# Layer-1 query splitting: the per-tile high/low splits in `heads_T` and `queries_split` are merged into one split over both token tiles

A Trainium2 kernel in Tile, reviewed for correctness before it was run.

## The reference

~~~python
import math
import jax, jax.numpy as jnp
from jax import lax
import numpy as np
D_MODEL = 2048
BATCH = 1
SEQ = 256
DEPTH = 2
GRID_W = 64
HEAD_DIM = 128
N_MIX_HEADS = 12
N_KV_HEADS = 4
N_MEM_HEADS = 4
N_MEM = 256
NA_WIN_H = 8
NA_WIN_W = 16
Q_BLOCK = 128
D_FF = 4 * D_MODEL
ROPE_THETA = 10000.0
EPS = 1e-6
N_MIXERS = 2
N_A_LAYERS = (DEPTH + 1) // N_MIXERS
N_B_LAYERS = DEPTH // N_MIXERS
MIX_WIDTH = N_MIX_HEADS * HEAD_DIM
KV_WIDTH = N_KV_HEADS * HEAD_DIM
MEM_WIDTH = N_MEM_HEADS * HEAD_DIM
A_IN_WIDTH = 3 * MIX_WIDTH + MEM_WIDTH
B_IN_WIDTH = MIX_WIDTH + 2 * KV_WIDTH + MEM_WIDTH
CAT_WIDTH = MIX_WIDTH + MEM_WIDTH
kernel_name = "hybrid_natten_axialgqa_encoder"
def rms_norm(x, g):
    xf = x.astype(jnp.float32)
    y = xf * lax.rsqrt(jnp.mean(xf * xf, axis=-1, keepdims=True) + EPS)
    return (y * g.astype(jnp.float32)).astype(x.dtype)
def split_heads(t, n_heads):
    return t.reshape(t.shape[0], t.shape[1], n_heads, HEAD_DIM)
def _rotate(x, ang):
    x1, x2 = jnp.split(x, 2, axis=-1)
    c, s = jnp.cos(ang), jnp.sin(ang)
    return jnp.concatenate([x1 * c - x2 * s, x2 * c + x1 * s], axis=-1)
def axial_rope(x):
    S = x.shape[1]
    t = jnp.arange(S)
    row = (t // GRID_W).astype(jnp.float32)
    col = (t % GRID_W).astype(jnp.float32)
    half = HEAD_DIM // 2
    inv_freq = jnp.power(jnp.float32(ROPE_THETA),
                         -jnp.arange(0, half, 2, dtype=jnp.float32) / half)
    ang_r = (row[:, None] * inv_freq)[:, None, :]
    ang_c = (col[:, None] * inv_freq)[:, None, :]
    xf = x.astype(jnp.float32)
    out = jnp.concatenate([_rotate(xf[..., :half], ang_r),
                           _rotate(xf[..., half:], ang_c)], axis=-1)
    return out.astype(x.dtype)
def neighbourhood_attention(q, k, v, rpb):
    B, S, H, dh = q.shape
    rows = S // GRID_W
    kh = min(NA_WIN_H, rows)
    qg = q.reshape(B, rows, GRID_W, H, dh)
    kg = k.reshape(B, rows, GRID_W, H, dh)
    vg = v.reshape(B, rows, GRID_W, H, dh)
    cols = jnp.arange(GRID_W)
    c0 = jnp.clip(cols - NA_WIN_W // 2, 0, GRID_W - NA_WIN_W)
    col_mask = (cols[None, :] >= c0[:, None]) & (cols[None, :] < c0[:, None] + NA_WIN_W)
    dc_idx = jnp.clip(cols[None, :] - cols[:, None] + NA_WIN_W - 1, 0, 2 * NA_WIN_W - 2)
    scale = HEAD_DIM ** -0.5
    def one_row(r):
        r0 = jnp.clip(r - kh // 2, 0, rows - kh)
        q_r = lax.dynamic_index_in_dim(qg, r, axis=1, keepdims=False)
        k_r = lax.dynamic_slice_in_dim(kg, r0, kh, axis=1)
        v_r = lax.dynamic_slice_in_dim(vg, r0, kh, axis=1)
        dr_idx = r0 + jnp.arange(kh) - r + NA_WIN_H - 1
        bias = rpb[:, dr_idx][:, :, dc_idx]
        bias = bias.transpose(0, 2, 1, 3).astype(jnp.float32)
        s = jnp.einsum('bchd,bikhd->bhcik', q_r, k_r).astype(jnp.float32) * scale + bias[None]
        s = jnp.where(col_mask[None, None, :, None, :], s, -jnp.inf)
        p = jax.nn.softmax(s.reshape(B, H, GRID_W, kh * GRID_W), axis=-1)
        p = p.reshape(B, H, GRID_W, kh, GRID_W).astype(v.dtype)
        return jnp.einsum('bhcik,bikhd->bchd', p, v_r)
    out = lax.map(one_row, jnp.arange(rows))
    return out.transpose(1, 0, 2, 3, 4).reshape(B, S, H * dh)
def gqa_block_attention(q, k, v):
    B, S, H, dh = q.shape
    kvh = k.shape[2]
    g = H // kvh
    nb = S // Q_BLOCK
    qb = q.reshape(B, nb, Q_BLOCK, kvh, g, dh).transpose(1, 0, 3, 4, 2, 5)
    scale = HEAD_DIM ** -0.5
    def one_block(q_blk):
        s = jnp.einsum('bkgqd,bskd->bkgqs', q_blk, k).astype(jnp.float32) * scale
        p = jax.nn.softmax(s, axis=-1).astype(v.dtype)
        return jnp.einsum('bkgqs,bskd->bqkgd', p, v)
    out = lax.map(one_block, qb)
    return out.transpose(1, 0, 2, 3, 4, 5).reshape(B, S, H * dh)
def memory_attention(qm, km, vm):
    B, S, h, dh = qm.shape
    s = jnp.einsum('bshd,bmhd->bhsm', qm, km).astype(jnp.float32) * (HEAD_DIM ** -0.5)
    p = jax.nn.softmax(s, axis=-1).astype(vm.dtype)
    return jnp.einsum('bhsm,bmhd->bshd', p, vm).reshape(B, S, h * dh)
def setup_inputs(seed: int = 0) -> dict:
    key = jax.random.key(seed)
    ks = jax.random.split(key, 16)
    f32 = jnp.float32
    def dense(k, shape, fan_in):
        return jax.random.normal(k, shape, f32) * (fan_in ** -0.5)
    def gain(k, shape):
        return 1.0 + 0.02 * jax.random.normal(k, shape, f32)
    return {
        "x": jax.random.normal(ks[0], (BATCH, SEQ, D_MODEL), f32),
        "mem": jax.random.normal(ks[1], (BATCH, N_MEM, D_MODEL), f32),
        "mem_norm": gain(ks[2], (D_MODEL,)),
        "attn_norm": gain(ks[3], (DEPTH, D_MODEL)),
        "mlp_norm": gain(ks[4], (DEPTH, D_MODEL)),
        "a_w_in": dense(ks[5], (N_A_LAYERS, D_MODEL, A_IN_WIDTH), D_MODEL),
        "a_rpb": 0.1 * jax.random.normal(ks[6], (N_A_LAYERS, N_MIX_HEADS, 2 * NA_WIN_H - 1, 2 * NA_WIN_W - 1), f32),
        "b_w_in": dense(ks[7], (N_B_LAYERS, D_MODEL, B_IN_WIDTH), D_MODEL),
        "b_q_norm": gain(ks[8], (N_B_LAYERS, HEAD_DIM)),
        "b_k_norm": gain(ks[9], (N_B_LAYERS, HEAD_DIM)),
        "w_mem_kv": dense(ks[10], (DEPTH, D_MODEL, 2 * MEM_WIDTH), D_MODEL),
        "w_o": dense(ks[11], (DEPTH, CAT_WIDTH, D_MODEL), CAT_WIDTH),
        "w_up": dense(ks[12], (DEPTH, D_MODEL, D_FF), D_MODEL),
        "w_down": dense(ks[13], (DEPTH, D_FF, D_MODEL), D_FF),
        "final_norm": gain(ks[14], (D_MODEL,)),
    }
def reference(x, mem, mem_norm, attn_norm, mlp_norm, a_w_in, a_rpb, b_w_in, b_q_norm,
              b_k_norm, w_mem_kv, w_o, w_up, w_down, final_norm):
    m = rms_norm(mem, mem_norm)
    h = x
    for i in range(DEPTH):
        n = rms_norm(h, attn_norm[i])
        j = i // N_MIXERS
        if i % N_MIXERS == 0:
            z = n @ a_w_in[j]
            q, k, v, qm = jnp.split(z, [MIX_WIDTH, 2 * MIX_WIDTH, 3 * MIX_WIDTH], axis=-1)
            mix = neighbourhood_attention(split_heads(q, N_MIX_HEADS), split_heads(k, N_MIX_HEADS),
                                          split_heads(v, N_MIX_HEADS), a_rpb[j])
        else:
            z = n @ b_w_in[j]
            q, k, v, qm = jnp.split(z, [MIX_WIDTH, MIX_WIDTH + KV_WIDTH, MIX_WIDTH + 2 * KV_WIDTH], axis=-1)
            q = axial_rope(rms_norm(split_heads(q, N_MIX_HEADS), b_q_norm[j]))
            k = axial_rope(rms_norm(split_heads(k, N_KV_HEADS), b_k_norm[j]))
            mix = gqa_block_attention(q, k, split_heads(v, N_KV_HEADS))
        km, vm = jnp.split(m @ w_mem_kv[i], 2, axis=-1)
        cross = memory_attention(split_heads(qm, N_MEM_HEADS), split_heads(km, N_MEM_HEADS),
                                 split_heads(vm, N_MEM_HEADS))
        h = h + jnp.concatenate([mix, cross], axis=-1) @ w_o[i]
        n = rms_norm(h, mlp_norm[i])
        h = h + jnp.square(jax.nn.relu(n @ w_up[i])) @ w_down[i]
    return rms_norm(h, final_norm)
_drawn_inputs = setup_inputs
def setup_inputs(seed=0):
    import zlib
    import numpy as np
    out = dict(_drawn_inputs(seed))
    spreads = {}
    factors = {'mem_norm': 8.0,
     'attn_norm': 7.34,
     'a_rpb': 3.061,
     'b_q_norm': 8.0,
     'b_k_norm': 8.0,
     'final_norm': 2.789}
    for name, (base, spread) in spreads.items():
        noise = np.random.default_rng([zlib.crc32(name.encode()), seed]).standard_normal(out[name].shape)
        drawn = base * np.exp(spread * noise) if base else spread * noise
        out[name] = __import__('jax').numpy.asarray(drawn.astype(out[name].dtype))
    for name, factor in factors.items():
        out[name] = (out[name] * factor).astype(out[name].dtype)
    return out
~~~

## The kernel before

This version passed the check below.

Parts that the change does not touch are left out, as marked.

~~~python
import math
from contextlib import ExitStack, nullcontext
import numpy as np
import concourse.bass as bass
import concourse.tile as tile
from concourse import mybir
from concourse._compat import with_exitstack
F32 = mybir.dt.float32
F32R = mybir.dt.float32r
BF16 = mybir.dt.bfloat16
AF = mybir.ActivationFunctionType
ALU = mybir.AluOpType
AX = mybir.AxisListType
P = 128
D = 2048
SEQ = 256
NT = SEQ // P
KT = D // P
DFF = 8192
HD = 128
NH = 12
NKV = 4
NMH = 4
GRID_W = 64
WIN_H, WIN_W = 8, 16
ROWS = SEQ // GRID_W
THETA = 10000.0
EPS = 1e-6
SCALE = HD**-0.5
CH = 2048
HALF = CH // 2
FIRST_CHUNKS = 3
UPS = DFF // P
LEAD = 4
RUNS = ((1, 2), *((0, 4), (1, 4)) * 7, (0, 2))
STEPPED = [sum(n for x, n in RUNS if x == q) for q in range(2)]
REST = (2, 0, 1, 3)
GUARDS = 2, 3
CROSSED = (3, 0)
CROSSED_NB = 2
CROSSED_AT = 192
VALUES_CROSSED = 0
VALUES_ORDER = 0, 1, 2, 6, 3, 7, 4, 5
VALUES_AT = 192
COMBINED_AT = 1, 3
MOVING_AT = 192
LAST_AT = 128
WIDE_AT = 480
WIDE = 192
AHEAD = 48
LAID_APART = False, True
LAST_COPY_AT = 0
U_AT = 64
STILL_AT = 64
ENTRY_AT = 192
LONGER = {"hi": 128, "lo": 128}
COPY_AT = 448
FINAL = (512, 768), (768, 1536)
XT_AT = 15
MEM_AT = 6, 6, 7, 7, 8, 8, 9, 9
Z_AT = 64, 224
Z_LONGER = 96, 416
MASKED = -1e30
C_COS = 0
C_SIN = C_COS + NT * HD
C_QN = C_SIN + NT * HD
C_KN = C_QN + HD
C_END = C_KN + HD
XW = KT * SEQ
GAINS = 5 * KT
G_MEM, G_A0, G_A1, G_M0, G_M1 = range(5)
NEAR = 160
STEP = SEQ - NEAR
# ... lines 74 to 129 left out
def encoder_kernel(ctx: ExitStack, tc: tile.TileContext, t: dict, out: bass.AP):
    nc = tc.nc
    pools = {}
    def opened(name, side="left", space=None, bufs=1):
        kw = {"space": space} if space else {}
        manager = tc.tile_pool(name=name, bufs=bufs, side=side, reuse_waits="tile", **kw)
# ... lines 136 to 150 left out
    def open_ring():
        at.ring = opened("ring")
        at.cat = opened("cat")
        for pool in (at.ring, at.cat):
            pool.tile([P, 64], F32, tag="pad", name="pad")
# ... lines 156 to 160 left out
    first = const.tile([P, GAINS + NT * D], F32, name="first")
    gains, mem0 = first[:, :GAINS], first[:, GAINS:]
    h = mem0.rearrange("p (a b) -> p a b", a=NT)
    raws = [at.ring.tile([P, CH], F32, tag="raw", bufs=3, name=f"raw{c}") for c in range(FIRST_CHUNKS)]
# ... lines 165 to 175 left out
    for c, src in ((FIRST_CHUNKS, t["w_km0"][3]), (FIRST_CHUNKS + 1, t["w_vm0"][0])):
        soon[c] = at.work.tile([P, CH], F32, tag="l4", name="raw_l4")
        for part in (slice(0, HALF), slice(HALF, CH)) if c == FIRST_CHUNKS else (slice(0, CH),):
            nc.sync.dma_start(soon[c][:, part], src[:, part])
    ident = const.tile([P, P], F32, name="ident")
    ones = const.tile([P, P], F32, name="ones")
    nc.gpsimd.memset(ones, 1.0)
    mhalf = const.tile([P, 8], F32, name="mhalf")
    nc.gpsimd.memset(mhalf, -0.5)
    warm = const.tile([P, 1], F32, name="warm")
    nc.scalar.activation(warm, mhalf[:, :1], AF.Exp)
    idle = at.att.tile([P, P], F32, tag="att", bufs=at.banks, name="idle")
# ... lines 188 to 196 left out
    def halves_of(w):
# ... lines 198 to 206 left out
        def prep(hf):
            if hf == 0:
# ... lines 209 to 211 left out
                else:
                    tiles["raw"] = at.ring.tile([P, CH], F32, tag="raw", bufs=3, name="raw")
# ... lines 214 to 284 left out
    def new_half(kind):
        s = slice(STILL_AT // 4, STILL_AT // 4 + HALF) if kind == "S" else slice(0, HALF)
        return tuple(at.ring.tile([P, HALF + n], F32R, tag=x, bufs=4, name=x)[:, s] for x, n in LONGER.items())
    def entered_half(src):
        hi = at.ring.tile([P, HALF + LONGER["hi"]], F32R, tag="hi", bufs=4, name="hi")[:, STILL_AT // 4 :][:, :HALF]
        lo = Entered(at.ring.tile([P, HALF + LONGER["lo"]], F32R, tag="lo", bufs=4, name="lo"))
        split_entered(hi, lo, src)
        return hi, lo
    def split_entered(hi, lo, src):
        first = nc.scalar.activation(hi, src, AF.Copy)
        for dst, s in ((lo.first, slice(0, P)), (lo.rest, slice(P, HALF))):
            last = nc.vector.tensor_tensor(dst, src[:, s], hi[:, s].bitcast(F32), op=ALU.subtract)
        return first, last
    pin = tc.keep_in_program_order
# ... lines 299 to 341 left out
    def begin():
        box["memT"] = at.cat.tile([P, KT, 512], F32R, tag="cat", name="memT")
# ... lines 344 to 389 left out
    def add_s(src, acts, done, place=None):
        def start(w):
            if place != 1:
                box["ps_s"] = at.acc.tile([P, 512], F32, tag="acc", name="ps_s")
# ... lines 394 to 399 left out
    def add_ms(blocks, acts, order, banks=None):
        ps = {}
        for n, (b, c) in enumerate(order):
            begins = all(o[0] != b for o in order[:n])
            def start(w, b=b, begins=begins):
                if begins:
                    both = two_banks("ps_m") if banks else None
                    ps[b] = [both[:, i] if banks else at.acc.tile([P, 512], F32, tag="acc", name="ps_m")
# ... lines 408 to 414 left out
    def rstd_of(ss, n, name):
        w = ss.shape[-1]
        v = small.tile([P, w], F32, tag="rs_v", name=f"{name}_v")
        nc.vector.tensor_scalar(v, ss, 1.0 / n, EPS, op0=ALU.mult, op1=ALU.add)
        r = small.tile([P, w], F32, tag="rs_r", name=f"{name}_r")
        nc.gpsimd.tensor_tensor(r, v, mhalf[:, :w], op=ALU.pow)
        return r
    def transposed(dst, src, ks, which):
        for a in range(0, len(ks), 2):
            pt = at.att.tile([P, 2, SEQ], F32, tag="att", bufs=at.banks, name="pt_n")
            for b, k in enumerate(ks[a : a + 2]):
                for i in range(NT):
                    nc.tensor.transpose(pt[:, b, i * P : (i + 1) * P], src(i, k), ident)
            for b, k in enumerate(ks[a : a + 2]):
                last = split_pair(dst, pt[:, b, :], which, k)
        return last
    def split_pair(dst, src, which, k, by_quarters=False):
        g = gain(which, k)
        hi, lo = dst[:, k, :SEQ], dst[:, k, SEQ:]
        if by_quarters:
            hi, lo = (x.rearrange("p (a j) -> p a j", j=32) for x in (hi, lo))
            src = src.rearrange("p t a j -> p (t a) j")
        first = nc.scalar.activation(hi, src, AF.Copy, scale=g)
        return first, nc.vector.scalar_tensor_tensor(lo, src, g, hi.bitcast(F32), op0=ALU.mult, op1=ALU.subtract)
    def along_free(r, res):
        blocks = at.work.tile([P, 4, NT, 32], F32, tag="sc", bufs=3, name="r_t")
        nc.vector.transpose(blocks.rearrange("p b t j -> p t b j"),
                            r[:, :, None, None].to_broadcast([P, NT, 4, 32]))
        raw = res.rearrange("p (t a j) -> p t a j", t=NT, a=4)
        for a in range(4):
            nc.gpsimd.dma_start(raw[:, :, a], blocks[a * 32 : (a + 1) * 32].rearrange("p b t j -> p (b t j)"))
    def summed(ps, name, row, factor=1.0):
        s = at.work.tile([P, SEQ], F32, tag="sum_s", name=f"{name}_s")
        nc.vector.scalar_tensor_tensor(s, ps, factor, row, op0=ALU.mult, op1=ALU.mult)
        return s
    def softmaxed(sc, src):
        n = sc.shape[-1]
        nm = small.tile([P, NT], F32, tag="nm", name="nm")
        sm = small.tile([P, NT], F32, tag="sm", name="sm")
        nc.vector.tensor_reduce(nm, src, axis=AX.X, op=ALU.max, negate=True)
        for s in range(NT):
            nc.scalar.activation(sc[:, s, :], src[:, s, :], AF.Exp, bias=nm[:, s : s + 1],
                                 accum_out=sm[:, s : s + 1])
        rs = small.tile([P, NT], F32, tag="rs", name="rs")
        box.setdefault("shares", []).append(nc.vector.reciprocal(rs, sm))
        for s in range(NT):
            box["scaled"] = nc.vector.tensor_scalar(sc[:, s, :], sc[:, s, :], rs[:, s : s + 1], None, op0=ALU.mult)
    def two_banks(name):
        return at.att.tile([P, NT, 512], F32, tag="two", bufs=1, name=name)
    def attend_near(qT, kT, bias):
        sc_ps = two_banks("sc_ps")
        both = kT.rearrange("p (n k) -> p n k", n=2)
        for i in range(NT):
            qh, ql = qT[:, i * P : (i + 1) * P], qT[:, SEQ + i * P : SEQ + (i + 1) * P]
            keys_near = both[:, :, i * STEP :][:, :, :NEAR]
            ps = sc_ps[:, i, : 2 * NEAR]
            nc.tensor.matmul(ps.rearrange("p (n k) -> p n k", n=2), qh, keys_near, start=True, stop=False,
                             skip_group_check=True)
            nc.tensor.matmul(ps[:, :NEAR], ql, keys_near[:, 0], start=False, stop=True, skip_group_check=True)
        room = at.work.tile([P, NT * SEQ], F32, tag="sc", bufs=3, name="sc")
        sc = room[:, : NT * NEAR].rearrange("p (t k) -> p t k", t=NT)
        nc.vector.tensor_tensor(sc, sc_ps[:, :, :NEAR], bias[:, : NT * NEAR].rearrange("p (t k) -> p t k", t=NT),
                                op=ALU.add)
        nc.vector.tensor_tensor(sc, sc_ps[:, :, NEAR : 2 * NEAR], sc, op=ALU.add)
        softmaxed(sc, sc)
        return room
    def of_low(q, i):
        x = SEQ + i * (P + box["layer"] * AHEAD)
        return q[..., x : x + P]
    def attend(qT, kT, bias=None):
        kT = kT if bias is not None or isinstance(kT, Far) else Near(kT)
        if bias is not None:
            return attend_near(qT, kT, bias)
        sc_ps = at.att.tile([P, NT, SEQ], F32, tag="att", bufs=at.banks, name="sc_ps")
        for s in range(NT):
            i = NT - 1 - s
            qh, ql = qT[:, i * P : (i + 1) * P], of_low(qT, i)
            kh, kl = kT.part(0), kT.part(1)
            ps = kT.out(sc_ps[:, s, :])
            pairs = [(qh, kh), (qh, kl), (ql, kh)]
            if box["layer"] and s == 0:
                pairs = pairs[2:] + pairs[:2]
            for n, (q, k) in enumerate(pairs):
                nc.tensor.matmul(ps, q, k, start=n == 0, stop=n == 2)
        sc = at.work.tile([P, NT, SEQ], F32, tag="sc", bufs=3, name="sc")
        softmaxed(sc, sc_ps)
        return sc
    def attend2(sc):
        pt = at.att.tile([P, NT, SEQ], F32, tag="att", bufs=at.banks, name="pt_a")
        for s in range(NT):
            i = NT - 1 - s
            for k in range(NT):
                nc.tensor.transpose(pt[:, k, i * P : (i + 1) * P], sc[:, s, k * P : (k + 1) * P], ident)
        pT = at.work.tile([P, 2, NT, SEQ], F32R, tag="pT", bufs=2 + box["layer"], name="pT")
        return pT, split(pT[:, 0], pT[:, 1], pt)
    def far_blocks(src, room):
        blocks = room[0].rearrange("p (b t k j) -> p b t k j", b=4, t=NT, k=4)
        raw = room[1].rearrange("p (t a k j) -> p t a k j", t=NT, a=4, k=4)
        box["turns"] = []
        for i in range(NT):
            box["turned"] = nc.vector.transpose(blocks[:, :, i].rearrange("p b k j -> p k b j"),
                                                src(i).rearrange("p (k n b) -> p k b n", k=4, b=4))
            box["turns"].append(box["turned"])
        for a in range(4):
            nc.sync.dma_start(raw[:, :, a].rearrange("p t k j -> p t (k j)"),
                              blocks[a * 32 : (a + 1) * 32].rearrange("p b t k j -> p (b t k j)"))
        return raw
    def arrived(dst, raw, k0, which):
        for n in range(4):
            last = split_pair(dst, raw[:, :, :, n], which, k0 + n, by_quarters=True)
        return last
    def turned_near(room):
        blocks = at.work.tile([P, NT * SEQ], F32, tag="sc", bufs=3, name="sc_t")
        own = room[:, : NT * (NEAR + 32)].rearrange("p (k x) -> p k x", k=NT)[:, :, :P]
        nc.vector.transpose(blocks[:, :SEQ].rearrange("p (b k j) -> p k b j", b=4, k=NT),
                            own.rearrange("p k (i b) -> p k b i", b=4))
        nc.vector.transpose(blocks[:, SEQ : SEQ + 64].rearrange("p (k j) -> p k j", k=NT),
                            room[:, P : P + 64].rearrange("p (k j) -> p k j", k=NT))
        pT = at.work.tile([P, 2, NT * SEQ], F32R, tag="pT", bufs=2 + box["layer"], name="pT_t")
        raw = pT[:, 1].bitcast(F32)
        beside = (slice(320, 352), slice(32, 64))
        for s in beside:
            nc.gpsimd.memset(raw[:, s], 0.0)
        for a in range(4):
            nc.sync.dma_start(raw[:, (a + 1) * 64 : (a + 2) * 64], blocks[a * 32 : (a + 1) * 32, :SEQ])
        nc.sync.dma_start(raw[96:, beside[0]], blocks[:32, SEQ + 32 : SEQ + 64])
        nc.sync.dma_start(raw[:32, beside[1]], blocks[96:, SEQ : SEQ + 32])
        return pT
    def turned(sc):
        if len(sc.shape) == 2:
            return turned_near(sc)
        blocks = at.work.tile([P, 4, NT, NT, 32], F32, tag="sc", bufs=3, name="sc_t")
        for s in range(NT):
            nc.vector.transpose(blocks[:, :, :, NT - 1 - s, :].rearrange("p b k j -> p k b j"),
                                sc[:, s, :].rearrange("p (k i b) -> p k b i", k=NT, b=4))
        pT = at.work.tile([P, 2, 4, NT, NT * 32], F32R, tag="pT", bufs=2 + box["layer"], name="pT_t")
# ... lines 551 to 558 left out
    def attend3(pT, v, head, cat):
        av = at.att.tile([P, 512], F32, tag="att", bufs=at.banks, name="av")
# ... lines 561 to 579 left out
        if near:
            src = at.work.tile([P, SEQ], F32, tag="sum_s", name="av_s")
# ... lines 582 to 613 left out
    ssq = [keep.tile([P, NT, 4], F32, name=f"ssq{i}") for i in range(4)]
    def get(name):
        return lambda: box[name]
    def wide(name, at=0):
        room = keep.tile([P, KT * 512 + WIDE], F32R, tag="wide", name=name)
        return room[:, at // 4 : at // 4 + KT * 512].rearrange("p (a b) -> p a b", b=512)
    def shifted(name):
        return Shifted(keep.tile([P, KT * 512 + WIDE], F32R, tag="wide", name=name))
    padded = [set(), set()]
    def apart(name, size):
        if LAID_APART[box["layer"]] and name not in padded[box["layer"]]:
            padded[box["layer"]].add(name)
            at.work.tile([P, size // 4], F32, tag=name, bufs=1, name=name)
    def keys(name):
        if box["layer"] == 0:
            apart("pad_k", 64)
        return at.work.tile([P, NMH, 512], F32R, tag="keys", bufs=1, name=name)
    def values(tag, name, bufs=None):
        if tag == "values":
            apart("pad_v", 64)
        if box["layer"]:
            return Rows(at.work.tile([P, 2 * NT * 512 + 64], F32R, tag=tag, bufs=bufs, name=name))
        return at.work.tile([P, 2, NT, 512], F32R, tag=tag, bufs=bufs, name=name)
    def head_of(v, hd):
        return lambda part, kt: v[:, part, kt, hd * HD : (hd + 1) * HD]
    def put_value(dst, ps, r):
        nc.scalar.activation(dst[0], ps, AF.Copy, scale=r)
        nc.vector.scalar_tensor_tensor(dst[1], ps, r, dst[0].bitcast(F32), op0=ALU.mult, op1=ALU.subtract)
    def put_values(v, ps, scale):
        for i in range(NT):
            put_value([v[:, part, i, :] for part in range(2)], ps[i], scale[:, i : i + 1])
    mem_k = dram.tile([P, NMH, 512], F32, name="mem_k")
    mem_v = dram.tile([P, NT, 2, 512], F32, name="mem_v")
    def km_done(layer, hd):
# ... lines 648 to 652 left out
        def put(w):
# ... lines 654 to 658 left out
            else:
                apart("pad_y", 64)
                k = at.work.tile([P, 512], F32R, tag="b_y2", name="km_w")
# ... lines 662 to 664 left out
    def vm_done(layer):
        def f(w):
# ... lines 667 to 670 left out
            for i in range(NT):
                v = at.work.tile([P, 2, 512], F32R, tag="pT", name="vm_w")
# ... lines 673 to 689 left out
    mem_sq = at.work.tile([P, 512], F32, tag="b_o", bufs=3, name="mem_sq")
    box["mem_col"] = keep.tile([P, NT], F32, name="mem_col")
    def mem_load():
        box["mem"] = keep.tile([P, KT * 512 + WIDE], F32, tag="wide", name="mem_t")[:, : NT * D].rearrange("p (a b) -> p a b", a=NT)
        for i in range(NT):
            pin(nc.sync.dma_start(box["mem"][:, i, :], t["mem_rows"][i * P : (i + 1) * P, :]))
    def mem_squares(j):
        i, b = j // 4, j % 4
        y = at.work.tile([P, 512], F32, tag="b_y", name="mem_y") if i else mem_sq
        pin(nc.scalar.activation(y, box["mem"][:, i, b * 512 : (b + 1) * 512], AF.Square, accum_out=ssq[1][:, i, b : b + 1]))
    def mem_stats():
        ss = small.tile([P, NT], F32, tag="ss0", name="mem_ss")
        nc.vector.tensor_reduce(ss, ssq[1], axis=AX.X, op=ALU.add)
        nc.vector.tensor_copy(box["mem_col"], rstd_of(ss, D, "mem"))
        box["mem_row"] = at.work.tile([P, SEQ], F32, tag="mem_row", bufs=1, name="mem_row")
# ... lines 705 to 708 left out
    def xT_load():
        box["xT"] = []
        for a in range(2):
            y = at.work.tile([P, 8, SEQ], F32, tag="l4", name="xT")
            pin(nc.sync.dma_start(y.rearrange("p a b -> p (a b)"), t["xT"][:, a * XW // 2 : (a + 1) * XW // 2]))
            box["xT"].append(y)
    def x_stats():
        ss = small.tile([P, NT], F32, tag="ss0", name="x_ss")
        for i in range(NT):
            for b in range(4):
                sq = at.work.tile([P, 512], F32, tag="b_y", name="sq")
                nc.scalar.activation(sq, h[:, i, b * 512 : (b + 1) * 512], AF.Square, accum_out=ssq[0][:, i, b : b + 1])
        nc.vector.tensor_reduce(ss, ssq[0], axis=AX.X, op=ALU.add)
        box["x_col"] = keep.tile([P, NT], F32, name="x_col")
        nc.vector.tensor_copy(box["x_col"], rstd_of(ss, D, "x"))
        box["x_row"] = at.work.tile([P, SEQ], F32, tag="x_row", bufs=1, name="x_row")
# ... lines 725 to 732 left out
    FIRST = ("p3", 6, 0), ("p1", 0, 1), ("p2", 2, 2)
    SECOND = ("p7", 4, 0), ("p6", 5, 1), ("p4", 1, 2), ("p5", 3, 3)
    GH = 4
    def combined(behind):
        room = at.work.tile([P, 2, 8, P], F32, tag="l4", name="c_v")
# ... lines 738 to 750 left out
    def crossed_values(g):
# ... lines 752 to 754 left out
        def begin(w):
            if "direct" not in sums:
                two, direct = ([at.acc.tile([P, 512], F32, tag="acc", name=n) for _ in range(NT)] for n in ("ps_x", "ps_m"))
# ... lines 758 to 777 left out
        def load():
            own["raw"] = at.ring.tile([P, CH], F32, tag="raw", bufs=3, name="raw")
# ... lines 780 to 782 left out
        def pre():
            own["s"] = at.work.tile([P, 2, 4, SEQ], F32, tag="l4", name="s_v")
# ... lines 785 to 788 left out
        def half(hf):
            first, last = hf == 0, hf == 1
            mine = {}
            def prep():
                mine["b"], mine["t"] = ([at.ring.tile([P, HALF + x], F32R, tag=y, bufs=4, name=y)[:, VALUES_AT // 4 :][:, : m * SEQ]
# ... lines 794 to 818 left out
    def a_q_done(hd):
        def f(w):
            q = at.work.tile([P, 512], F32R, tag="b_y", name="qT")
# ... lines 822 to 825 left out
    def a_k_done(hd):
        def f(w):
            apart("pad_e", 96)
            k = at.work.tile([P, 512], F32R, tag="b_y2", name="kT")
            s = summed(w.ps, "k", box["x_row"])
            box["last_k"] = box["k_split", hd] = split(k[:, :SEQ], k[:, SEQ:], s)
            b = at.work.tile([P, (ROWS + 2) * GRID_W], F32, tag="b_o", bufs=3, name="bias")
# ... lines 833 to 837 left out
    def a_qm_done(hd):
        def f(w):
            if hd == 0:
                box["cat"] = at.cat.tile([P, KT, 512], F32R, tag="cat", name="cat0")
            q = at.work.tile([P, 512], F32R, tag="b_y", name="qmT")
# ... lines 843 to 856 left out
    def sum_squares(which, i, nb):
        sq = at.side.tile([P, 512], BF16, tag="junk", bufs=1, name="sq")
        nc.scalar.activation(sq, h[:, i, nb * 512 : (nb + 1) * 512], AF.Square,
                             accum_out=ssq[which][:, i, nb : nb + 1])
    def mean_square(which, n, name):
        s = small.tile([P, NT], F32, tag="ss0", name="ss_t")
        nc.vector.tensor_reduce(s, ssq[which][:, :, :n], axis=AX.X, op=ALU.add)
        v = keep.tile([P, NT], F32, tag=name, name=name)
# ... lines 865 to 870 left out
    def o_done(layer, nb):
        which = 2 * layer
        def guard():
            box["near"] = mean_square(which, GUARDS[layer], "near")
            box["scale"] = keep.tile([P, NT], F32, tag="scale", name="scale")
            nc.gpsimd.tensor_tensor(box["scale"], box["near"], mhalf[:, :NT], op=ALU.pow)
            box["hT"] = shifted(f"hT{layer}")
        def begun():
            y = at.side.tile([P, NT, 512], F32, tag="T", bufs=2, name="h_s")
# ... lines 880 to 882 left out
        def scaled(b):
            if b < 2:
                box["room", b] = at.side.tile([P, 2, 1024], F32, tag="b", bufs=3, name="h_t")
                y = box["room", b][:, 0]
            else:
                y = at.side.tile([P, 1024], F32, tag="T", bufs=2, name="h_s")
# ... lines 889 to 901 left out
        def inv():
            v = mean_square(which, 4, "full")
            box["inv"] = keep.tile([P, NT], F32, tag="inv", name="inv")
            nc.vector.reciprocal(v, v)
            nc.vector.tensor_tensor(box["inv"], v, box["near"], op=ALU.mult)
            box["ninv"] = keep.tile([P, NT], F32, tag="ninv", name="ninv")
# ... lines 908 to 947 left out
    def sums_ahead():
        pairs = [4 * c + 2 * hf for c in CROSSED for hf in range(2)]
        room = at.work.tile([P, 2, 8, P], F32, tag="l4", name="c_x")
        box["crossed"] = keep.tile([P, len(pairs), 2, 4, P], F32R, tag="wide", name="a_x")
# ... lines 952 to 966 left out
    def crossed_works(done):
# ... lines 968 to 970 left out
        def begin(w):
            if "direct" not in sums:
                direct = [at.att.tile([P, 512], F32, tag="att", bufs=at.banks, name="ps_m") for _ in range(NT)]
# ... lines 974 to 979 left out
        def fold():
            z = at.side.tile([P, 4, SEQ], F32, tag="T", bufs=2, name="z_x")
# ... lines 982 to 990 left out
        def half(n, c, hf):
            own = {}
            last = n == 2 * len(CROSSED) - 1
            def load():
                chunks[c] = at.ring.tile([P, CH], F32, tag="raw", bufs=3, name="raw")
# ... lines 996 to 998 left out
            def pre():
                b, s = blocks(), at.side.tile([P, 2, 4, SEQ], F32, tag="T", bufs=2, name="s_x")
# ... lines 1001 to 1005 left out
            def prep():
                own["b"] = [at.ring.tile([P, HALF + x], F32R, tag=y, bufs=4, name=y)[:, CROSSED_AT // 4 :][:, : 3 * SEQ]
# ... lines 1008 to 1011 left out
                room = at.side.tile([P, 2, HALF], F32R, tag="b", bufs=3, name="t_x")
# ... lines 1013 to 1060 left out
    def side_padded():
        if box.get("side") is not at.side:
            box["side"] = at.side
            at.side.tile([P, 8], F32, tag="pad_s", bufs=1, name="pad_s")
    def half_of_side(raw, hf, place=0):
        s = slice(place // 4, place // 4 + HALF)
        tiles = tuple(at.side.tile([P, HALF + 64], F32R, tag=n, bufs=2, name=n)[:, s] for n in ("uh", "ul"))
# ... lines 1068 to 1070 left out
    def entered_half_of_side(raw):
        hi, lo = (at.side.tile([P, HALF + 64], F32R, tag=n, bufs=2, name=n) for n in ("uh", "ul"))
# ... lines 1073 to 1076 left out
    def loaded(src, tag):
        raw = at.side.tile([P, CH], F32, tag=tag, bufs=3 if tag == "b" else 2, name=f"raw_{tag}")
        nc.sync.dma_start(raw, src)
        return raw
    def z_room(n, name, kind):
        return at.mlp.tile([P, CH + Z_LONGER[n] // 4], kind, tag=f"z{n}", name=name)
    def up_grains(layer, m):
# ... lines 1084 to 1102 left out
        def prepared(hf):
            half = 2 * m + hf
            if lead and half in (2, 4, 5, 6, 7):
                if half < 5:
                    room = at.side.tile([P, 2, HALF], F32R, tag="b", bufs=3, name="u_b")
# ... lines 1108 to 1111 left out
                else:
                    s = slice(U_AT // 4, U_AT // 4 + HALF)
                    own[hf] = tuple(at.mlp.tile([P, CH], F32R, tag=x, name=f"u_{x}")[:, s] for x in ("th", "tl"))
# ... lines 1115 to 1119 left out
            if not lead and hf == 0:
                room = at.side.tile([P, 256], F32R, tag="junk", bufs=1, name="u_0")
                own["first"] = room[:, COPY_AT // 4 :][:, :P]
                nc.scalar.activation(own["first"], own["raw"][:, :P], AF.Copy)
        def run(hf):
            if m == hf == 0:
                closed("cat", "ring")
                at.mlp = opened("mlp")
                last = at.mlp.tile([P, 14 * P], F32R, tag="a", bufs=6, name="hT_l")[:, LAST_COPY_AT // 4 :][:, :SEQ]
                nc.scalar.activation(last, box["hT"][:, KT - 1, :SEQ].bitcast(F32), AF.Copy)
                box["hT0"] = Plain(box["hT"], last)
            if hf == 0:
                if lead:
                    pool, tag, bufs = (at.att, "att", at.banks) if m == 2 else (at.acc, "acc", None)
                    own["ps"] = pool.tile([P, 512], F32, tag=tag, bufs=bufs, name="ps_u")[:, :SEQ]
# ... lines 1135 to 1156 left out
    def squared(layer, m, ps):
        e = m % 2
        if e == 0:
            box["c"] = at.mlp.tile([P, 8, P], F32, tag="c", bufs=2, name="c")
# ... lines 1161 to 1167 left out
        if pair >= max(STEPPED):
            a = at.mlp.tile([P, 2, 4, P], F32R, tag="a", bufs=6, name="a_p")
            split(a[:, 0], a[:, 1], c[:, :4])
        else:
# ... lines 1172 to 1174 left out
            a = at.mlp.tile([P, 2, 7, P], F32R, tag="a", bufs=6, name="a_s")
# ... lines 1176 to 1178 left out
            if pair >= min(STEPPED):
                n = pair - min(STEPPED)
                if n == 0:
                    box["a_0"] = at.mlp.tile([P, max(STEPPED) - min(STEPPED), 2, P], F32R, tag="a", bufs=6, name="a_0")
# ... lines 1183 to 1194 left out
    def down_grains(layer, n, begins, ends, sooner):
        q, j = STEPS[n]
        own = {}
        def load():
            own["b"] = at.side.tile([P, 4, 512], F32, tag="b", bufs=3, name="b")
# ... lines 1200 to 1205 left out
        def lift():
            b, s = own["b"], at.side.tile([P, 4, 512], F32, tag="T", bufs=2, name="t")
# ... lines 1208 to 1216 left out
        def prep_first():
            own["first"] = tuple(at.mlp.tile([P, 3 * 512], F32R, tag=x, name=x) for x in ("bh", "bl"))
            with tc.issue_after((box["squared", 1] if n == 0 else box["summed_up", 1]).ins) if n < 2 else nullcontext():
                split(*own["first"], own["b"].rearrange("p a b -> p (a b)")[:, : 3 * 512])
        def prep_second():
            own["second"] = tuple(at.mlp.tile([P, CH], F32R, tag=x, name=x) for x in ("th", "tl"))
# ... lines 1223 to 1259 left out
    def open_strassen(layer):
# ... lines 1261 to 1265 left out
        for x in first + second if layer else second + first:
            box["ps"][x] = at.sums.tile([P, 512], F32, tag=x, name="ps_u" if x == "up" else x)
            box["unused"].add(x)
    def sum_of(name):
        if name in box["unused"]:
            box["unused"].remove(name)
        else:
            box["ps"][name] = at.sums.tile([P, 512], F32, tag=name, name="ps_u" if name == "up" else name)
# ... lines 1274 to 1289 left out
    DIRECT = {"p2": (1, 0), "p3": (1, 1), "p4": (0, 0)}
    SHARED = ("p1", "p5", "p6", "p7")
# ... lines 1292 to 1305 left out
    def plain_grains(layer, nb, at_chunk):
# ... lines 1307 to 1313 left out
        def prep(c, hf):
            if (at_chunk + c) % 2 == 0:
                own[c, hf] = half_of_side(own[c], hf, MOVING_AT)
            else:
                own[c, hf] = tuple(at.mlp.tile([P, HALF], F32R, tag="bt"[hf] + x, name=f"{x}_p") for x in "hl")
                box["rest"] = split(*own[c, hf], own[c][:, hf * HALF : (hf + 1) * HALF])
        PIECES = [(c, hf, ((UPS // 2 - min(STEPPED)) // 2 - nc_ + c) * 4 + hf * 2, 2) for c in range(nc_) for hf in range(2)]
        def begin():
# ... lines 1322 to 1324 left out
            w.ps = [at.acc.tile([P, 512], F32, tag="acc", name="ps_m") for _ in range(NT)]
            if last:
                w.ps.append(at.acc.tile([P, 512], F32, tag="acc", name="ps_m"))
# ... lines 1328 to 1359 left out
    SOON, SOONER = (8, 5, 4), (8, 8, 4)
    STEPS = steps_of_runs()
# ... lines 1362 to 1373 left out
    def load_gf():
        box["gf"] = keep.tile([P, D], F32, tag="wide", name="gf")
# ... lines 1376 to 1392 left out
    def down_done(layer, nb):
        def f(w):
# ... lines 1395 to 1409 left out
            def turn():
                both = at.side.tile([P, 2, 1024], F32, tag="T", bufs=2, name="n_t")
# ... lines 1412 to 1421 left out
            else:
# ... lines 1423 to 1430 left out
                def norm():
                    box["rstd"] = keep.tile([P, NT], F32, name="rstd1")
# ... lines 1433 to 1436 left out
    def share(i, src, width, factor=D ** -0.5):
        n = box["shares_of", i] = box["shares_of", i] + 1
        sq = at.side.tile([P, 512], BF16, tag="junk", bufs=1, name="sq")
        nc.scalar.activation(sq[:, :width], src, AF.Square, scale=factor, accum_out=box["mean", i][:, n : n + 1])
    def first_shares(i):
        s = small.tile([P, 4], F32, tag="b_ss", name="fin_s")
# ... lines 1443 to 1445 left out
        if i:
            per = box["per"][:, i : i + 1]
            pin(nc.vector.tensor_scalar(m, m, per, per, op0=ALU.mult, op1=ALU.mult))
            box["per_d"] = small.tile([P, 1], F32, tag="mx", name="per_d")
# ... lines 1450 to 1455 left out
    def root(i):
        m = small.tile([P, 1], F32, tag="rs_v", name="fin_v")
        pin(nc.vector.tensor_reduce(m, box["mean", i][:, : 1 + box["shares_of", i]], axis=AX.X, op=ALU.add))
        r = small.tile([P, 1], F32, tag="rs_r", name="fin_r")
# ... lines 1460 to 1463 left out
    def scaled(i, r, a, b):
        pin(nc.vector.tensor_scalar(h[:, i, a:b], h[:, i, a:b], r, None, op0=ALU.mult))
    def first_part(i, r):
        nc.scalar.activation(h[:, i, :512], h[:, i, :512], AF.Copy, scale=r)
        stored(nc.scalar, i, 0, 512)
    def finish(products, others, second):
        w = products(0, 0, 0, 512)
        hs = last_sum(w, 0)
        share(0, hs, 512)
        others[0]()
        r = root(0)
        pin(nc.vector.tensor_tensor(hs, hs, box["gf"][:, D - 512 :], op=ALU.mult))
        second()
        first_part(0, r)
        scaled(0, r, 512, D)
        stored(nc.sync, 0, 512, D)
        halves = [(1, D - 512, D - 256), (2, D - 256, D)]
        sums = [w.ps[bank][:, n * 256 : (n + 1) * 256] for n, (bank, _, _) in enumerate(halves)]
        for ps, (_, a, b) in zip(sums, halves):
            nc.scalar.activation(ps, h[:, 1, a:b], AF.Copy, scale=box["per"][:, 1:2])
        products(1, 1, 0, 256)
        share(1, sums[0], 256)
        others[1]()
        products(1, 2, 256, 512)
        share(1, sums[1], 256)
        r = root(1)
        _, a, b = halves[0]
        pin(nc.vector.tensor_tensor(h[:, 1, a:b], sums[0], box["gf"][:, a:b], op=ALU.mult))
        first_part(1, r)
        for c, d in FINAL:
            scaled(1, r, c, d)
            stored(nc.sync, 1, c, d)
        scaled(1, r, a, b)
        _, a, b = halves[1]
        pin(nc.vector.scalar_tensor_tensor(h[:, 1, a:b], sums[1], r, box["gf"][:, a:b], op0=ALU.mult, op1=ALU.mult))
        stored(nc.sync, 1, D - 512, D)
    add_o(0)
    add_mlp(0)
    def rope_tables(name, c, factor=1.0):
        cst = box["cst"]
        g = cst[:, c : c + HD]
        apart("pad_p", 192)
        cg = at.work.tile([P, NT, HD], F32, tag="cos", bufs=1, name=f"cos_{name}")
        sg = at.work.tile([P, NT, HD], F32, tag="sin", bufs=1, name=f"sin_{name}")
        gs = g.rearrange("p (a b c) -> p a b c", a=2, b=2)
        for i in range(NT):
            pin(nc.vector.scalar_tensor_tensor(cg[:, i, :], cst[:, C_COS + i * HD : C_COS + (i + 1) * HD], factor, g,
                                               op0=ALU.mult, op1=ALU.mult))
            s = cst[:, C_SIN + i * HD : C_SIN + (i + 1) * HD].rearrange("p (a b c) -> p a b c", a=2, b=2)
            d = sg[:, i, :].rearrange("p (a b c) -> p a b c", a=2, b=2)
            for b in range(2):
                pin(nc.vector.scalar_tensor_tensor(d[:, :, b, :], s[:, :, b, :], factor, gs[:, :, 1 - b, :],
                                                   op0=ALU.mult, op1=ALU.mult))
        box["rope"] = (cg, sg)
    def rope_load():
        box["cst"] = at.work.tile([P, C_END], F32, tag="l4", name="cst")
        pin(nc.sync.dma_start(box["cst"], t["cst"]))
        later(4, rope_tables, "k", C_KN)
    def heads_T(src, nh, dst):
        for a in range(0, nh, 2):
            pt = at.att.tile([P, 2, SEQ], F32, tag="att", bufs=at.banks, name="pt_h")
            for b in range(2):
                for i in range(NT):
                    nc.tensor.transpose(pt[:, b, i * P : (i + 1) * P],
                                        src[i][:, (a + b) * HD : (a + b + 1) * HD], ident)
            for i in range(NT):
                split(dst[:, a : a + 2, i * P : (i + 1) * P], of_low(dst[:, a : a + 2], i), pt[:, :, i * P : (i + 1) * P])
    def room_of_head(name):
        return at.work.tile([P, 1024], F32, tag="pT", bufs=3, name=name)
    def keys_far(src, room):
        box["k_raw"] = far_blocks(lambda i: src[i], (room_of_head("h_b"), room[:, 2].bitcast(F32)))
    def keys_split(dst):
        hi, lo = (dst[:, n].rearrange("p k (c j) -> p k c j", j=32) for n in range(2))
        split(hi, lo, box["k_raw"].rearrange("p t a k j -> p k (t a) j"))
    def queries_far(src):
        box["q_raw"] = far_blocks(lambda i: src[i], (room_of_head("h_b"), room_of_head("h_r")))
    def queries_split(dst):
        for i in range(NT):
            hi, lo = (x.rearrange("p k (a j) -> p k a j", j=32) for x in (dst[:, :, i * P : (i + 1) * P], of_low(dst, i)))
            split(hi, lo, box["q_raw"][:, i].rearrange("p a k j -> p k a j"))
    def queries_aside(src):
        raws = []
        for i in range(NT):
            blocks, raw = (at.work.tile([P, 512], F32, tag=x, name=f"{x}_h") for x in ("b_y2", "b_y"))
            with tc.issue_after(box["pT", 5][1].ins):
                nc.vector.transpose(blocks.rearrange("p (b k j) -> p k b j", b=4, k=4),
                                    src[i].rearrange("p (k n b) -> p k b n", k=4, b=4))
            for a in range(4):
                nc.gpsimd.dma_start(raw[:, a * P : (a + 1) * P], blocks[a * 32 : (a + 1) * 32])
            raws.append(raw)
        box["q_raw"] = raws
    def queries_beside(dst):
        for i, raw in enumerate(box["q_raw"]):
            hi, lo = (x.rearrange("p k (a j) -> p k a j", j=32) for x in (dst[:, :, i * P : (i + 1) * P], of_low(dst, i)))
            split(hi, lo, raw.rearrange("p (a k j) -> p k a j", a=4, k=4))
    def normed_heads(w, wait=False):
        cg, sg = box["rope"]
        outs = []
        def turned_by(y, y2, o, i):
            nc.vector.tensor_tensor(o, y, cg[:, i, None, :].to_broadcast([P, 4, HD]), op=ALU.mult)
            yv = y.rearrange("p h (a b c) -> p h a b c", a=2, b=2)
            y2v = y2.rearrange("p h (a b c) -> p h a b c", a=2, b=2)
            sv = sg[:, i, :].rearrange("p (a b c) -> p a b c", a=2, b=2)
            for a in range(2):
                for b in range(2):
                    nc.vector.tensor_tensor(y2v[:, :, a, b, :], yv[:, :, a, 1 - b, :],
                                            sv[:, None, a, b, :].to_broadcast([P, 4, 32]), op=ALU.mult)
            nc.vector.tensor_tensor(o, o, y2, op=ALU.add)
        for i in range(NT):
            y2 = at.work.tile([P, 4, HD], F32, tag="b_y2", name="b_y2")
            ss = small.tile([P, 4], F32, tag="b_ss", name="b_ss")
            for j in range(4):
                nc.scalar.activation(y2[:, j, :], w.ps[i][:, j * HD : (j + 1) * HD], AF.Square,
                                     scale=box["rstd"][:, i : i + 1], accum_out=ss[:, j : j + 1])
            r = rstd_of(ss, HD, "b_r")
            nc.gpsimd.tensor_scalar(r, r, box["rstd"][:, i : i + 1], None, op0=ALU.mult)
            y = at.work.tile([P, 4, HD], F32, tag="b_y", name="b_y")
            for j in range(4):
                nc.scalar.activation(y[:, j, :], w.ps[i][:, j * HD : (j + 1) * HD], AF.Copy, scale=r[:, j : j + 1])
            o = at.work.tile([P, 4, HD], F32, tag="b_o", bufs=2, name="b_o")
            if i and wait:
                with tc.issue_after(box["shares"][-3].ins):
                    turned_by(y, y2, o, i)
            else:
                turned_by(y, y2, o, i)
            outs.append(o.rearrange("p a b -> p (a b)"))
        return outs
    def b_k_done(w):
        outs = normed_heads(w)
        room = at.work.tile([P, 3, NKV * SEQ], F32R, tag="keys", bufs=1, name="kT1")
        box["kT"] = room[:, :2].rearrange("p n (k c) -> p n k c", k=NKV)
        later(4, keys_far, outs, room)
        later(6, keys_split, box["kT"])
        later(3, rope_tables, "q", C_QN, SCALE)
    def b_v_done(w):
        box["vb"] = values("values", "vb", 1)
        put_values(box["vb"], w.ps, box["rstd"])
    def b_q_done(blk):
        def f(w):
            outs = normed_heads(w, blk == 2)
            apart("pad_e", 96)
            qT = at.work.tile([P, 4, 512 + 64], F32R, tag="l4", name="qT1")
            if blk == 0:
                later(1, queries_far, outs)
                later(3, queries_split, qT)
# ... lines 1609 to 1622 left out
    def b_qm_done(w):
        outs = []
        rs = small.tile([P, NT], F32, tag="mx", name="qm_s")
        nc.vector.tensor_scalar(rs, box["rstd"], SCALE, None, op0=ALU.mult)
        for i in range(NT):
            y = at.work.tile([P, 4, HD], F32, tag="b_y", name="b_ym").rearrange("p a b -> p (a b)")
            nc.scalar.activation(y, w.ps[i], AF.Copy, scale=rs[:, i : i + 1])
            outs.append(y)
        qT = at.work.tile([P, 4, 512 + 64], F32R, tag="l4", name="qmT1")
        box["cat"] = at.cat.tile([P, KT, 512], F32R, tag="cat", name="cat1")
# ... lines 1633 to 1722 left out
def kernel(**inputs):
# ... lines 1724 to 1769 left out
    t = {
        n: nc.dram_tensor(f"in_{n}", v.shape, mybir.dt.from_np(v.dtype), kind="ExternalInput").ap()
        for n, v in arrays.items()
    }
    out = nc.dram_tensor("out_0", (SEQ, D), F32, kind="ExternalOutput").ap()
# ... lines 1775 to 1779 left out
~~~

## The change

In layer 1 the transposed queries are stored as a high part and a low part, and each was produced with one split per 128-token tile. The change adds a helper, `by_tiles`, which views both parts of a query tile as `[p, k, t, x]`. One ScalarE copy and one VectorE subtract then cover both token tiles. This halves the instruction count of the split and saves the fixed cost of each instruction, while the consumers stay as they are.

~~~diff
--- before.py
+++ after.py
@@ -480,8 +480,11 @@
         return room
     def of_low(q, i):
         x = SEQ + i * (P + box["layer"] * AHEAD)
         return q[..., x : x + P]
+    def by_tiles(q):
+        hi, lo = q[..., :SEQ], q[..., SEQ:].rearrange("p k (t x) -> p k t x", t=NT)[..., :P]
+        return hi.rearrange("p k (t x) -> p k t x", t=NT), lo
     def attend(qT, kT, bias=None):
         kT = kT if bias is not None or isinstance(kT, Far) else Near(kT)
         if bias is not None:
             return attend_near(qT, kT, bias)
@@ -1525,10 +1528,9 @@
             for b in range(2):
                 for i in range(NT):
                     nc.tensor.transpose(pt[:, b, i * P : (i + 1) * P],
                                         src[i][:, (a + b) * HD : (a + b + 1) * HD], ident)
-            for i in range(NT):
-                split(dst[:, a : a + 2, i * P : (i + 1) * P], of_low(dst[:, a : a + 2], i), pt[:, :, i * P : (i + 1) * P])
+            split(*by_tiles(dst[:, a : a + 2]), pt.rearrange("p b (t x) -> p b t x", t=NT))
     def room_of_head(name):
         return at.work.tile([P, 1024], F32, tag="pT", bufs=3, name=name)
     def keys_far(src, room):
         box["k_raw"] = far_blocks(lambda i: src[i], (room_of_head("h_b"), room[:, 2].bitcast(F32)))
@@ -1537,11 +1539,10 @@
         split(hi, lo, box["k_raw"].rearrange("p t a k j -> p k (t a) j"))
     def queries_far(src):
         box["q_raw"] = far_blocks(lambda i: src[i], (room_of_head("h_b"), room_of_head("h_r")))
     def queries_split(dst):
-        for i in range(NT):
-            hi, lo = (x.rearrange("p k (a j) -> p k a j", j=32) for x in (dst[:, :, i * P : (i + 1) * P], of_low(dst, i)))
-            split(hi, lo, box["q_raw"][:, i].rearrange("p a k j -> p k a j"))
+        hi, lo = (x.rearrange("p k t (a j) -> p k t a j", j=32) for x in by_tiles(dst))
+        split(hi, lo, box["q_raw"].rearrange("p t a k j -> p k t a j"))
     def queries_aside(src):
         raws = []
         for i in range(NT):
             blocks, raw = (at.work.tile([P, 512], F32, tag=x, name=f"{x}_h") for x in ("b_y2", "b_y"))
~~~

## The check

The check is the build for the chip, then a run in the instruction-level simulator with its race detector on. The run must end, and the outputs must be finite and agree with the reference within bounds. The ways it can end:

A. it passes
B. a data race: two accesses to the same memory (SBUF, PSUM or DRAM) that nothing orders, a PSUM bank conflict among them
C. a semaphore race: a wait that different increments can meet, or an increment or clear that is not ordered with a wait and can change what the wait sees
D. deadlock or hang: instructions wait on each other for ever, whether the build finds the cycle, the simulator stops, or the run times out
E. NaN or inf turns up in an output or on the way
F. wrong values: finite, but they differ from the reference by more than the check allows
G. a read of memory that was never written or still holds another tile's data, or an access out of bounds
H. the build refuses the kernel: no space, an operand or instruction that the hardware rules do not allow, or a check of the builder such as low-precision accumulation
I. the chip stops the program with an error

## The review, before the run

**Layout of the low part (least trusted).** The reader is unchanged: `x = SEQ + i * (P + box["layer"] * AHEAD)`.
- In layer 1 with `AHEAD = 48` the pitch is 176. `of_low(q, 0)` is columns 256..383 and `of_low(q, 1)` is columns 432..559.
- The old writers used the same `of_low`, so writer and reader agreed.

The new writer takes its pitch from the tile width: `q[..., SEQ:].rearrange("p k (t x) -> p k t x", t=NT)[..., :P]`.
- The layer-1 tiles are `at.work.tile([P, 4, 512 + 64], F32R, tag="l4", name="qT1")`, and `qmT1` has the same shape.
- 576 - 256 = 320, and halved this gives a pitch of 160. Tile 0 lands at 256..383, which is right. Tile 1 lands at 416..543, 16 columns too early.
- The pitches would agree only for a width of 512 + 96, or for `AHEAD = 32`. Neither is in the code.

**What the reader then finds.** `attend` reads 432..559 for `i = 1`. Columns 432..543 hold low parts of the wrong tokens, shifted by 16. No visible code writes 544..559 of this tile.
- `qT1` lives in tag `l4`, whose slots earlier held `raw_l4`, `xT`, `c_v`, `s_v` and `cst`.
- For k = 0 the range is floats 544..559 of the slot, inside those earlier tiles, so the bytes still belong to an earlier tile.
- For k = 3 it is 2272..2287, past the 2048 floats of the visible earlier tiles, so it may never have been written.

**When it is met.** In layer 1 `pairs = pairs[2:] + pairs[:2]` at `s == 0` puts `(ql, kh)` first, with `i = NT - 1 - s = 1`. The first score matmul of a head using such a tile therefore reads the bad range. The simulator should refuse that read before any output is compared.

**Access-pattern rank (second doubt).** `queries_split` now passes `[P, 4, 2, 4, 32]`, four free dims.
- The Trainium skill's page on DVE scalar operands describes a tensor-tensor layout of three 3-D patterns.
- After merging adjacent dims each operand fits in three. The source has t step 512 = 4 × 128, so (t a) merges. In `hi` t, a and j are contiguous. In `lo` (a j) merges to 128.
- If the builder does not merge dims, the subtract is refused at build. The visible compute operands have at most three free dims, so no line closes this.

**Checked and found safe.**
- `hi` is `q[..., :SEQ]` with t step 128, the same columns as `dst[:, :, i * P : (i + 1) * P]`.
- The source order `p t a k j -> p k t a j` gives the same element order as the old per-`i` loop.
- In `heads_T`, `pt` is `[P, 2, SEQ]` F32, 2 KiB and one bank. All four transposes come before the split in program order, and Tile orders the reads after them.
- In `heads_T` every operand has three free dims: 2, 2 and 128.
- `queries_beside` still writes through `of_low`, so the block using it keeps the 176 pitch. This confirms that the consumers did not move.
- Both new writes stay inside the tile, since 416 + 128 = 544 is below 576.
- Semaphores, slot counts and pool order are unchanged. The single write overlaps the read range, so Tile still draws the dependency and no race appears.
- The split arithmetic is the same, and `F32R` with `bitcast(F32)` is handled as before.

**If the read were allowed.** The low-part correction of 128 queries would be misaligned and 16 columns would hold stale data or NaN. That would show as wrong values or NaN later, but the refused read comes first.

Chances: A 4%, B 1%, C 1%, D 1%, E 5%, F 9%, G 63%, H 15%, I 1%.

Forecast: G

## The result

The version read memory that it had not written, or went out of bounds.

~~~text
RuntimeError: Attempt to read data for sbuf tensor qmT1_12090 (id: 1521) accessed memory that's potentially conflicting with
  - raw_b_11516 (line 1081, id: 1445)
~~~

## The repair

A later version passed the same check. Against the failing version:

~~~diff
--- before.py
+++ after.py
@@ -42,18 +42,19 @@
 VALUES_CROSSED = 0
 VALUES_ORDER = 0, 1, 2, 6, 3, 7, 4, 5
 VALUES_AT = 192
 COMBINED_AT = 1, 3
 MOVING_AT = 192
 LAST_AT = 128
 WIDE_AT = 480
 WIDE = 192
 AHEAD = 48
+HIGH_AT = 320
 LAID_APART = False, True
 LAST_COPY_AT = 0
 U_AT = 64
 STILL_AT = 64
 ENTRY_AT = 192
 LONGER = {"hi": 128, "lo": 128}
 COPY_AT = 448
 FINAL = (512, 768), (768, 1536)
 XT_AT = 15
@@ -472,32 +473,35 @@
                              skip_group_check=True)
             nc.tensor.matmul(ps[:, :NEAR], ql, keys_near[:, 0], start=False, stop=True, skip_group_check=True)
         room = at.work.tile([P, NT * SEQ], F32, tag="sc", bufs=3, name="sc")
         sc = room[:, : NT * NEAR].rearrange("p (t k) -> p t k", t=NT)
         nc.vector.tensor_tensor(sc, sc_ps[:, :, :NEAR], bias[:, : NT * NEAR].rearrange("p (t k) -> p t k", t=NT),
                                 op=ALU.add)
         nc.vector.tensor_tensor(sc, sc_ps[:, :, NEAR : 2 * NEAR], sc, op=ALU.add)
         softmaxed(sc, sc)
         return room
+    def of_high(q, i):
+        x = i * P + box["layer"] * HIGH_AT
+        return q[..., x : x + P]
     def of_low(q, i):
-        x = SEQ + i * (P + box["layer"] * AHEAD)
+        x = i * (P + AHEAD) if box["layer"] else SEQ + i * P
         return q[..., x : x + P]
     def by_tiles(q):
-        hi, lo = q[..., :SEQ], q[..., SEQ:].rearrange("p k (t x) -> p k t x", t=NT)[..., :P]
-        return hi.rearrange("p k (t x) -> p k t x", t=NT), lo
+        hi, lo = q[..., HIGH_AT:], q[..., : SEQ + 2 * AHEAD]
+        return hi.rearrange("p k (t x) -> p k t x", t=NT), lo.rearrange("p k (t x) -> p k t x", t=NT)[..., :P]
     def attend(qT, kT, bias=None):
         kT = kT if bias is not None or isinstance(kT, Far) else Near(kT)
         if bias is not None:
             return attend_near(qT, kT, bias)
         sc_ps = at.att.tile([P, NT, SEQ], F32, tag="att", bufs=at.banks, name="sc_ps")
         for s in range(NT):
             i = NT - 1 - s
-            qh, ql = qT[:, i * P : (i + 1) * P], of_low(qT, i)
+            qh, ql = of_high(qT, i), of_low(qT, i)
             kh, kl = kT.part(0), kT.part(1)
             ps = kT.out(sc_ps[:, s, :])
             pairs = [(qh, kh), (qh, kl), (ql, kh)]
             if box["layer"] and s == 0:
                 pairs = pairs[2:] + pairs[:2]
             for n, (q, k) in enumerate(pairs):
                 nc.tensor.matmul(ps, q, k, start=n == 0, stop=n == 2)
         sc = at.work.tile([P, NT, SEQ], F32, tag="sc", bufs=3, name="sc")
         softmaxed(sc, sc_ps)
@@ -1549,19 +1553,19 @@
             with tc.issue_after(box["pT", 5][1].ins):
                 nc.vector.transpose(blocks.rearrange("p (b k j) -> p k b j", b=4, k=4),
                                     src[i].rearrange("p (k n b) -> p k b n", k=4, b=4))
             for a in range(4):
                 nc.gpsimd.dma_start(raw[:, a * P : (a + 1) * P], blocks[a * 32 : (a + 1) * 32])
             raws.append(raw)
         box["q_raw"] = raws
     def queries_beside(dst):
         for i, raw in enumerate(box["q_raw"]):
-            hi, lo = (x.rearrange("p k (a j) -> p k a j", j=32) for x in (dst[:, :, i * P : (i + 1) * P], of_low(dst, i)))
+            hi, lo = (x.rearrange("p k (a j) -> p k a j", j=32) for x in (of_high(dst, i), of_low(dst, i)))
             split(hi, lo, raw.rearrange("p (a k j) -> p k a j", a=4, k=4))
     def normed_heads(w, wait=False):
         cg, sg = box["rope"]
         outs = []
         def turned_by(y, y2, o, i):
             nc.vector.tensor_tensor(o, y, cg[:, i, None, :].to_broadcast([P, 4, HD]), op=ALU.mult)
             yv = y.rearrange("p h (a b c) -> p h a b c", a=2, b=2)
             y2v = y2.rearrange("p h (a b c) -> p h a b c", a=2, b=2)
             sv = sg[:, i, :].rearrange("p (a b c) -> p a b c", a=2, b=2)
~~~

## Which parts matter

Each of these was run through the same check:

- only the part of the repair at lines 51 to 51 (from `LAID_APART = False, True`) of the failing version: read memory that it had not written, or went out of bounds, as before
- the repair without its part at lines 494 to 494 (from `qh, ql = qT[:, i * P : (i + 1) * P], of_low(qT, i)`) of the failing version: read memory that it had not written, or went out of bounds, as before

## Why

**The fault.** The split writer and the `attend` reader compute the position of the second low tile from different quantities. The reader's line is unchanged: `x = SEQ + i * (P + box["layer"] * AHEAD)`. In layer 1 that is a pitch of 128 + 48 = 176, so tile 1 is read at columns 432..559.

The new writer is `q[..., SEQ:].rearrange("p k (t x) -> p k t x", t=NT)[..., :P]`. Its pitch is whatever is left of the tile, halved. `qmT1` is `[P, 4, 512 + 64]`, so 576 - 256 = 320 columns remain and the pitch is 160. Tile 1 is written at 416..543.

Per head the written columns are 0..383 and 416..543. The read of 432..559 finds 16 columns, 544..559, that no line shown fills.

**How the message arises.** In `attend`, `s = 0` gives `i = NT - 1 - s = 1`. In layer 1 `pairs[2:] + pairs[:2]` puts `(ql, kh)` first, so the earliest query read of a head is the bad one. The low read for `i = 0` covers 256..383 and is fully written.

The 16 columns still belong to `raw_b_11516 (line 1081, id: 1445)`. The three added lines of `by_tiles` move the line `raw = at.side.tile(...)` in `loaded` from 1078 to 1081. The holder is therefore a chunk loaded into the side pool, not an earlier `l4` tile.

**The repair.** Both positions now come from the same constants.
- The low view is `q[..., : SEQ + 2 * AHEAD]`: 352 columns, halved to a pitch of 176. Low tiles lie at 0..127 and 176..303, and `of_low` reads `i * (P + AHEAD)`, the same columns.
- The high view is `q[..., HIGH_AT:]`: 320..447 and 448..575, which is what `of_high` reads.

The parts changed places so that a view starting at the first low column fits. With the low part last, such a view would need 256 + 352 = 608 columns and the tile has 576. With it first, the discarded padding of the second low tile may overlap the high region in the view only.

This is a cure, since writer and reader now name the same columns. The layer-0 branches of `of_high` and `of_low` give the old positions, so they change nothing there.

**What the runs decide.** `HIGH_AT = 320` alone still fails, because it only defines a name. The repair without the new `qh, ql` line also fails. The old `qh` reads columns 128..255 for `i = 1`, and 128..175 is now low padding that nothing writes. The move of the reader is therefore needed.

The change in `queries_beside` was not tested apart. By the code it is needed for the blocks that use it, since they would otherwise write the high part at 0..255, over columns of the low part, and leave 320..575, which `of_high` reads, unwritten. This is not run.

A smaller repair by the arithmetic leaves the layout alone: take the low view as `q[..., 224:]` with pitch 176 and keep `[..., 32:160]`. That gives 256..383 and 432..559. Not run.

**Not settled.** The message does not name the head or the instruction. The run does not show whether `qT1` would have been refused as well.

## On a chip

Yes, by the code: nothing there would stop the read. For the second token tile, 112 queries would take the low part of the query 16 places later, and the last 16 would take leftover bytes of another tile, so the layer-1 scores of that tile, for the heads split this way, would be wrong or worse. No run above shows a chip.

## The review in hindsight

The review was right, and the deciding step was to compute the pitch on both sides: "halved this gives a pitch of 160" against the reader's 176. It went on to the 16 columns nobody writes, and to the pair order that makes the bad read the first one. It also named `qmT1` among the affected tiles.

It guessed the wrong holder of the stale bytes. It listed earlier `l4` tiles such as `raw_l4` and `cst`, while the tool names `raw_b`, a tile of the side pool. It reasoned inside one tag, although the code opens and closes pools at run-through, as in `closed("cat", "ring")`. The lines that would show whether and when the work pool is reopened are left out, and the forecast did not depend on this point.

Its second doubt, the five-dimensional operands in `queries_split`, is closed by the repair. That version keeps those lines unchanged and passes.

## What to carry to other kernels

When several slices are merged into one strided view, compute the view's step from the actual tile width and compare it with the step every unchanged reader uses. A `rearrange` that splits "the rest of the tile" takes its pitch from the allocation, not from the constant the readers use. Check also that count times pitch fits the tile, including padding that a later slice throws away. If the layout moves as the cure, move every reader and every other writer with it: the repair without the new `qh, ql` line, a reader, failed the same way.
